# A change to a kernel

A Trainium2 kernel in raw Bass. Each change is traced through the code before it is run; then its result is given, and at the end why.

## The inputs

From the reference program:

~~~python
D_MODEL = 1024
BATCH = 1
SEQ = 1024
DEPTH = 1
CHUNK = 64
POOL_WIDTH = 1024
POOL_WINDOWS = (2, 4, 8, 16)
POOL_GROUPS = len(POOL_WINDOWS)
POOL_GROUP_WIDTH = POOL_WIDTH // POOL_GROUPS
HGRN_WIDTH = 1024
HGRN_EXPAND = 128
HGRN_HEADS = HGRN_WIDTH // HGRN_EXPAND
HGRN_HEAD_V = HGRN_WIDTH // HGRN_HEADS
MIX_WIDTH = POOL_WIDTH + HGRN_WIDTH
IN_WIDTH = 2 * POOL_WIDTH + 4 * HGRN_WIDTH
EPS = 1e-6
MIX_WIDTH_2 = D_MODEL
HEAD_DIM = 64
ATTN_WIDTH = MIX_WIDTH_2 // 2
ATTN_HEADS = ATTN_WIDTH // HEAD_DIM
SGU_WIDTH = MIX_WIDTH_2 - ATTN_WIDTH
SGU_GROUP_DIM = 64
SGU_GROUPS = SGU_WIDTH // SGU_GROUP_DIM
SGU_CHUNK = 128
DILATED_PATTERNS = ((128, 1), (512, 4), (2048, 16))
BLOCK_Q = 128
ROPE_THETA = 500000.0
ROT_DIM = HEAD_DIM // 4
ROT_HALF = ROT_DIM // 2
D_FF = ((8 * D_MODEL // 3 + 255) // 256) * 256
IN_PROJ_WIDTH = 3 * ATTN_WIDTH + 2 * SGU_WIDTH
RMS_EPS = 1e-6
LN_EPS = 1e-5
_drawn_inputs = setup_inputs
def setup_inputs(seed=0):
    out = dict(first_inputs(seed))
    for name, value in second_inputs(seed + 1).items():
        if name != "x":
            out[name + "_2"] = value
    return out
def setup_inputs(seed=0):
    import zlib
    import numpy as np
    out = dict(_drawn_inputs(seed))
    spreads = {}
    factors = {'ada_b': 3.178,
     'pool_scale': 12.975,
     'hgrn_norm_w': 10.055,
     'sgu_ln_gain_2': 6.401,
     'sgu_ln_bias_2': 35.819}
    for name, (base, spread) in spreads.items():
        noise = np.random.default_rng([zlib.crc32(name.encode()), seed]).standard_normal(out[name].shape)
        drawn = base * np.exp(spread * noise) if base else spread * noise
        out[name] = __import__('jax').numpy.asarray(drawn.astype(out[name].dtype))
    for name, factor in factors.items():
        out[name] = (out[name] * factor).astype(out[name].dtype)
    return out
~~~

## The kernel

This version passes the check below. Parts that the changes do not touch are left out, as marked.

~~~python
import math
from contextlib import ExitStack
import numpy as np
import concourse.bass as bass
import concourse.mybir as mybir
F32 = mybir.dt.float32
F32R = mybir.dt.float32r
I32 = mybir.dt.int32
ACT = mybir.ActivationFunctionType
ALU = mybir.AluOpType
AX = mybir.AxisListType
P = 128
D = 1024
S = 1024
KT = D // P
NT = S // P
HALF = 512
PAGE = 1024
HEADS = 8
# ... lines 20 to 23 left out
GROUPS = 4
# ... lines 25 to 42 left out
VEC = [("ada_b", 24), ("norm_pre_w", 8), ("pool_scale", 8), ("hgrn_lower_bounds", 8),
       ("hgrn_norm_w", 1), ("pre_mix_norm_2", 8), ("attn_out_norm_2", 4), ("sgu_out_norm_2", 4),
       ("pre_ffn_norm_2", 8), ("sgu_b_spatial_2", 8)]
VROW, VROWS = {}, 0
for _name, _n in VEC:
    VROW[_name] = VROWS
    VROWS += _n
U_HGRN = 0
U_POOL = U_HGRN + 4 * HEADS
U_OUT = U_POOL + 4 * GROUPS
U_IN2 = U_OUT
U_OUT2 = U_IN2 + 20
U_DOWN = U_OUT2
RAW = 4
# ... lines 57 to 59 left out
OUT = {name: a + 1 for a, name in enumerate(("U2", "U3", "C22", "U4", "C21", "C11", "C12"))}
READ_BY = {"S2": "U2", "S1": "U4", "S3": "U3", "A22": "C21", "A12": "C11", "S4": "C12"}
W_SLOT = {"A11": 0, "S2": 1, "S1": 2, "A12": 3, "S3": 4, "A22": 5, "S4": 6}
X_OF = {"A11": "B11", "S2": "T2", "S1": "T1", "S3": "T3", "A22": "T4", "A12": "B21", "S4": "B22"}
BANK_OF = {name: b for b, name in enumerate(FIRST_PRODUCTS)}
# ... lines 65 to 68 left out
D_OP = {name: a for a, name in enumerate(DOWN)}
# ... lines 70 to 84 left out
O_TAIL = 2
O_BASE = 8
O_LANDED = {"B11": (0, 1), "T2": (0, 2), "T4": (0, 3), "T3": (2, 1), "T1": (2, 2), "B22": (4, 1), "B21": (6, 1)}
# ... lines 88 to 94 stand in the diff
O_S1, O_S2, O_S4 = 4, 12, 34
O_C = {"X": 0, "U2": 4, "U3": 8, "C22": 12, "U4": 16, "C21": 20, "C12": 24, "C11": 28}
O_BANKS = {2: None, 3: "U2", 4: "C22", 5: "C21", 6: "C12"}
# ... lines 98 to 102 left out
Q_POOL = {"T3": 0, "T2": QJ, "T1": 2 * QJ, "S3": 3 * QJ, "S1": 4 * QJ, "T4": 5 * QJ, "S4": 6 * QJ}
# ... lines 104 to 118 left out
C_U, C_G, C_Q, C_F, C_V, C_GH = 0, 8, 16, 24, 32, 40
IN2_BLOCKS = [0, 4, 1, 2, 3]
B_IQ, B_IK, B_IV, B_IU, B_IVS = [IN2_BLOCKS.index(_b) for _b in range(5)]
# ... lines 122 to 128 left out
X_BANKS = 7
KEEP_WARM = 44
ACC_OPS = KT + 1
CHUNK_BUFS = 4
# ... lines 133 to 138 left out
def program(nc, ap):
    ctx = ExitStack()
    with ctx:
        def sb(name, shape, dt=F32):
            return ctx.enter_context(nc.sbuf_tensor(name, shape, dt))
# ... lines 144 to 155 left out
        arena = sb("arena", [P, 27 * PAGE])
        arena_at = nc.sbuf_base - 27 * PAGE * 4
        ident = sb("ident", [P, P])
        ones = sb("ones", [P, P])
# ... lines 160 to 162 left out
        psum = ctx.enter_context(nc.psum_tensor("psum", [P, 8, HALF], F32))
# ... lines 164 to 169 left out
        def page(i, n=1):
            return arena[:, i * PAGE:(i + n) * PAGE]
        def tiles(i, n=NT):
            return page(i, n).rearrange("p (t c) -> p t c", c=PAGE)
# ... lines 174 to 179 left out
        silu_c = st[:, 0:8]
        c_col = silu_c
# ... lines 182 to 185 left out
        lb_tmp = st[:, 48:56]
        ss = st[:, 56:72]
# ... lines 188 to 199 left out
        X0 = 0
        ADA = 8
        ACC = 26
        GATE_W = 25
        VECS, SQUARES = 20, 21
# ... lines 205 to 217 left out
        chunk_w = lambda c: page(ADA + 2 * (c % CHUNK_BUFS), 2).rearrange("p (k c) -> p k c", c=2 * P)
# ... lines 219 to 222 left out
        first_raw_k = lambda s: (first_raw if s < 2 else w_raw)[:, s, :].rearrange("p (k c) -> p k c", c=P)
        gate_part = [page(GATE_W)[:, h * HALF:(h + 1) * HALF] for h in range(2)]
        acc_mm = psum[:, X_BANKS, P:P + 2 * KT]
# ... lines 226 to 311 left out
        raw_in = [sem(f"raw_in{i}") for i in range(RAW)]
        w_rounded, w_ready, w_used = sem("w_rounded"), sem("w_ready"), sem("w_used")
        c_in, const_in, vec_in, pos_in, row_in = sem("c_in"), sem("const_in"), sem("vec_in"), sem("pos_in"), sem("row_in")
        x_in = [sem(f"x_in{t}") for t in range(NT)]
        ada_in = [sem(f"ada_in{i}") for i in range(4)]
        gate_in, gate_acc = [sem(f"gate_in{h}") for h in range(2)], sem("gate_acc")
        ones_set, silu_done, ada_acc, mod_mm, mod_done = (sem("ones_set"), sem("silu_done"), sem("ada_acc"),
                                                          sem("mod_mm"), sem("mod_done"))
        lb_step = sem("lb_step")
        ss_done, ms_done, sqrt_done, rstd_done = sem("ss_done"), sem("ms_done"), sem("sqrt_done"), sem("rstd_done")
        xn_done, tr_full, hi_done, lo_done = sem("xn_done"), sem("tr_full"), sem("hi_done"), sem("lo_done")
# ... lines 323 to 343 left out
        mean_done, var_done, lnorm = sem("mean_done"), sem("var_done"), sem("lnorm")
# ... lines 345 to 359 left out
        b_in = [(s_, 64) for s_ in ada_in] + [(bias_in, 16), (freq_in, FREQ_BASE + 16)]
        b22_taken, t_sum, t_rounded = sem("b22_taken"), sem("t_sum"), sem("t_rounded")
        x_ready = {"T1": sem("t1_ready"), "T2": sem("t2_ready"), "T3": sem("t3_ready"), "T4": sem("t4_ready"),
# ... lines 363 to 365 left out
        tw_in, tw_done, tw_sent = spat_in, s0_done, freq_in
        ob_in = [(c_in, 16), (const_in, 32), (vec_in, 16 * len(VEC)), (gate_in[0], 16 * (KT + 1)), (rc_in, 16), (pw_in, 32), (pos_in, 16)]
        qb_in = {"B11": (c_in, 112), "B12": (const_in, 128), "B22": (rc_in, 48), "B21": (vec_in, 16 * len(VEC) + 64)}
# ... lines 369 to 376 left out
        def landed_b(name, j):
            q, turn = O_LANDED[name]
            s_, base = ob_in[q + (j // 4 if name != "B21" else 0)]
            return s_, base + (32 * turn if name != "B21" else 64)
# ... lines 381 to 383 left out
        w_in_fm, gate_fm, up_fm = fm(ap["w_in"]), fm(ap["w_gate_2"]), fm(ap["w_up_2"])
# ... lines 385 to 389 left out
        def _(sp):
            ada_v = ap["ada_w"][0].rearrange("(k p) n -> k p n", p=P)
            ada_c = ap["ada_w"][0].rearrange("(k p) (a f c) -> a f p k c", p=P, a=3, c=P)
            def load_chunk(c):
                for a in range(2):
                    sp.dma_start(chunk_w(c)[:, :, a * P:(a + 1) * P], ada_c[a][c]).then_inc(ada_in[c % 4], 16)
            def load_x0(t):
                sp.dma_start(tiles(X0)[:, t, :], ap["x"][0, t * P:(t + 1) * P, :]).then_inc(x_in[t], 16)
            def slot_fm(s):
                return w_raw[:, s, :].rearrange("p (k c) -> p k c", c=P)
            def slot_tm(s):
# ... lines 401 to 429 stand in the diff
                load(s, slot_fm(s), w_in_fm[1 + (C_F, C_GH)[s]])
            sp.dma_start(lvl_mask[:], ap["k_level_mask"]).then_inc(const_in, 16)
            sp.dma_start(pos.bitcast(I32), ap["positions_2"][0].rearrange("(t p) -> p t", p=P), allow_slow_non_contiguous=True).then_inc(pos_in, 16)
            def load_head(h, slots=range(4)):
                for s in slots:
                    sp.wait_ge(w_ready, 4 * h + s - 3)
                    load(s, slot_fm(s), w_in_fm[h + (C_F, C_GH, C_V, C_Q)[s]])
            def load_t(h):
                for name in T_NAMES:
                    b = T_OF[name]
                    sp.dma_start(t_page[name], out_w[int(b[1] == "1")][int(b[2] == "2")][:, bass.ds(2 * h, 2), :]).then_inc(tw_in, 16)
            def store_t(h):
                sp.wait_ge(tw_done, 4 * h + 4)
                for name in T_NAMES:
# ... lines 444 to 460 stand in the diff
                if m >= 2:
                    sp.wait_ge(gate_acc, m - 1)
# ... lines 463 to 469 left out
            for i, g in enumerate(G_ORDER):
                for s in range(4):
                    sp.wait_ge(w_ready, U_POOL + 4 * i + s - 3)
                    load(s, slot_fm(s), w_in_fm[2 * g + s // 2 + (C_U, C_G)[s % 2]])
                    if (i, s) == (2, 2):
                        sp.wait_ge(task_full, TASKS * (HEADS - 1) + TASK_O)
# ... lines 476 to 481 left out
            sp.wait_ge(w_used, U_OUT)
            for j in range(0, OJ, 2):
                load_out("B11", j)
            for name in ("T3", "B22"):
                for j in range(0, OJ, 2):
                    load_out(name, j)
            for j in range(0, OJ, 2):
                sp.wait_ge(ob_lo, O_BASE + j + 2)
                load_out("T2", j)
            for j in range(0, OJ, 2):
                sp.wait_ge(ob_lo, O_BASE + OJ + j + 2)
                load_out("T1", j)
# ... lines 494 to 496 left out
            for j in range(0, OJ, 2):
                sp.wait_ge(ob_lo, O_BASE + 2 * OJ + j + 2)
                load_out("T4", j)
            sp.wait_ge(o_ssum, O_BASE + O_POOL["S4"] + OJ)
            for t in T_ORDER:
                sp.dma_start(XO[:, t, :], ap["x"][0, t * P:(t + 1) * P, :]).then_inc(x_in[t], 16)
            sp.wait_ge(o_step, ON - 4)
            for b, blk in enumerate(IN2_BLOCKS):
                for s in range(4):
                    sp.wait_ge(w_ready, U_IN2 + 4 * b + s - 3)
                    load(s, slot_tm(s), w_in2_tm[blk][s])
            sp.wait_ge(w_ready, U_DOWN)
            sp.wait_ge(w_used, U_DOWN)
            for name in ("B12", "B22", "B11", "B21"):
                sp.dma_start(q_tile[name], out2_w[int(name[1] == "1")][int(name[2] == "2")]).then_inc(qb_in[name][0], 16)
            def load_x(t):
                sp.dma_start(XR[:, t, :], x_mid[0][t]).then_inc(x_in[t], 16)
            sp.wait_ge(spilled[0], 16 * NT)
            sp.wait_ge(tr_full, T_BASE[3] + 4)
# ... lines 516 to 590 left out
            for n in range(6, DN):
# ... lines 592 to 598 left out
                if n in (59, 70):
# ... lines 600 to 602 left out
                    for t in range(4):
                        sp.dma_start(x[:, t, :], x_mid[1][t0 + t]).then_inc(x_in[t0 + t], 16)
            for a, t in enumerate(range(NT)):
# ... lines 606 to 609 left out
        def _(pool):
            unit_scale = ones[:].rearrange("p (a n) -> p a n", a=1).to_broadcast([P, KT, P])
            def split(u, s, landed, after, by_act=0):
                c = s % 2
                raw = w_raw[:, s, :]
                pool.wait_ge(raw_in[s], landed)
                if after is not None:
                    pool.wait_ge(*after)
                pool.tensor_tensor(w_hi[:, c, :].rearrange("p (a n) -> p a n", n=P), raw.rearrange("p (a n) -> p a n", n=P),
                                   unit_scale, ALU.mult).then_inc(w_rounded, 1)
                pool.wait_ge(w_rounded, u + (2 * KT - 3 - by_act))
                pool.tensor_tensor(w_lo[:, c, :], raw, w_hi[:, c, :].bitcast(F32), ALU.subtract).then_inc(w_ready, 1)
            TT = pool.tensor_tensor
            for s in range(4):
                pool.wait_ge(raw_in[s], 16)
# ... lines 625 to 631 left out
                pool.wait_ge(w_rounded, 2 * k + 2)
                x = TT(first_lo[:, :, at], w_raw[:, 2:4, at], first_hi[:, :, at].bitcast(F32), ALU.subtract)
                x.then_inc(first_ready, 1) if k < KT - 1 else x.then_inc(w_ready, 2)
# ... lines 635 to 652 stand in the diff
                A11, A12, A21, A22 = [o_raw[x][j] for x in ("A11", "A12", "A21", "A22")]
                if name == "S3":
                    out, x, y, op = o_raw["S3"][j], A21, A11, ALU.subtract
# ... lines 656 to 667 left out
            pool.wait_ge(w_used, U_OUT)
            pool.wait_ge(o_done, HEADS)
# ... lines 670 to 691 left out
            for s in range(4):
                split(U_IN2 + 4 + s, s, 16 * (U_IN2 // 4) + 32, (w_used, U_IN2 + (1, 2, 5, 6)[s]), 4)
            with pool.Fori(U_IN2 // 4 + 2, U_DOWN // 4) as i:
                for s in range(4):
                    split(4 * i + s, s, 16 * i + 16, (w_used, 4 * i + s - 1), 4)
            def q_sum(name, j):
                A11, A12, A21, A22, S3 = [q_raw[x][:, j, :] for x in ("A11", "A12", "A21", "A22", "S3")]
                B11, B12, B22, B21, T2, T1 = [q_tile[x][:, j, :] for x in ("B11", "B12", "B22", "B21", "T2", "T1")]
                if name == "T3":
                    out, x, y, op = B12, B12, B22, ALU.subtract
                elif name == "T2":
                    pool.wait_ge(o_ssum, Q_POOL0 + Q_POOL["T3"] + j + 1)
                    out, x, y, op = T2, B11, B12, ALU.subtract
                elif name == "T1":
                    pool.wait_ge(o_ssum, Q_POOL0 + Q_POOL["T2"] + j + 1)
                    out, x, y, op = T1, B22, T2, ALU.subtract
# ... lines 708 to 714 left out
                elif name == "T4":
                    pool.wait_ge(ob_lo, Q_BLO + j + 1)
                    pool.wait_ge(o_ssum, Q_POOL0 + Q_POOL["T1"] + j + 1)
# ... lines 718 to 746 left out
            for s in range(2):
                pool.wait_ge(raw_in[s], 16 * (U_DOWN // 4 + 1))
            pool.wait_ge(tr_full, T_BASE[4])
# ... lines 750 to 761 left out
            for q, name in enumerate(FIRST_PRODUCTS):
                if q == 4:
                    pool.wait_ge(tr_full, T_BASE[4] + KT)
# ... lines 765 to 773 left out
            for k in range(4):
                pool.wait_ge(t_rounded, 12 + k + 1)
                TT(x_lo["T4"][:, k, :], r21[:, k, :], x_hi["T4"][:, k, :].bitcast(F32), ALU.subtract).then_inc(x_ready["T4"], 1)
# ... lines 777 to 790 left out
        def _(pe):
# ... lines 792 to 814 left out
            def transposes(n, src, order=range(KT), ready=None):
                ring = T_SLOTS[n]
                for a, k in enumerate(order):
# ... lines 818 to 824 left out
                    mm.then_inc(tr_full, 1)
# ... lines 826 to 828 left out
            def transpose_half(n, half, ks, src=None):
                for k in ks:
# ... lines 831 to 836 left out
                    mm.then_inc(tr_full, 1)
# ... lines 838 to 848 left out
            x0 = tiles(X0)
            def x_transposes(half):
                for k in range(KT):
# ... lines 852 to 854 left out
                    for a in range(4):
                        t = 4 * half + a
# ... lines 857 to 874 stand in the diff
            def first_k(u, half, k):
                wh, wl = [x[:, k * P:(k + 1) * P] for x in first_weights(u)]
# ... lines 877 to 881 left out
            pe.wait_ge(ones_set, 1)
            for _ in range(KEEP_WARM):
                pe.matmul(psum[:, X_BANKS, 0:P], ones[:], ones[:], start=True, stop=True)
            pe.wait_ge(const_in, 16)
            pe.wait_ge(xn_done, 4)
# ... lines 887 to 895 stand in the diff
                fm_unit(j % 2, out).then_inc(w_used, 1)
            def blocks128(x, i):
# ... lines 898 to 947 left out
            def task_ms(h):
                pe.wait_ge(sq_done, h + 1)
                for half in range(2):
                    mm = pe.matmul(psum[:, 4 + half, :], ones[:], page(B_SQ)[:, half * HALF:(half + 1) * HALF], start=True, stop=True)
# ... lines 952 to 977 left out
            for k in range(KT):
# ... lines 979 to 986 left out
                for u in range(3):
                    for half in range(2):
                        mm = first_k(u, half, k)
                    if k == KT - 1:
                        mm.then_inc(w_used, 1)
                first_k(3, 0, k)
            pe.wait_ge(mod_done, 2 * KT + 1)
            for k in range(KT):
                mm = first_k(3, 1, k)
            mm.then_inc(w_used, 1)
            def gate_rows():
# ... lines 998 to 1001 left out
                mm.then_inc(mod_mm, 1)
            def z_half(it, j, half):
# ... lines 1004 to 1009 left out
                if half:
                    mm.then_inc(w_used, 1)
# ... lines 1012 to 1014 left out
            def pool_slot(g, j):
                if j % 2 == 0:
                    pe.wait_ge(pu_done, 2 * g + j // 2) if g or j else pe.wait_ge(vt_done, HEADS)
                else:
                    pe.wait_ge(pg_done, 2 * g + j // 2) if g or j > 1 else pe.wait_ge(q_done, HEADS)
# ... lines 1020 to 1022 left out
            def pool_mix(g):
# ... lines 1024 to 1027 left out
                for dt in range(2):
                    if g:
                        pe.wait_ge(pmix_done, 2 * g + dt - 1)
                    else:
                        pe.wait_ge(o1_done if dt == 0 else ln_done, HEADS)
                    if g == GROUPS - 2 and dt == 1:
                        pe.wait_ge(mod_done, 2 * KT + 2)
# ... lines 1035 to 1040 left out
            def pool_half(j, half):
# ... lines 1042 to 1045 left out
                if half:
                    mm.then_inc(w_used, 1)
# ... lines 1048 to 1189 left out
            def q_transpose(k):
                for t in range(NT):
                    mm = pe.transpose(blocks128(two_banks(Q_SLOT[k]), t), (att_o, u_b)[k // 4][:, t, (k % 4) * P:(k % 4 + 1) * P], ident[:])
                mm.then_inc(tr_full, 1)
# ... lines 1194 to 1249 left out
            def b_transpose(k):
                if k >= 2:
                    pe.wait_ge(x_ready["B22"], k - 1)
                for e in range(2):
# ... lines 1254 to 1256 left out
                    mm.then_inc(tr_full, 1)
# ... lines 1258 to 1288 left out
            def gu_pair(i):
                for q, name in enumerate(PRODUCTS):
# ... lines 1291 to 1298 left out
            with pe.Fori(1, FT) as i:
# ... lines 1300 to 1331 left out
        def _(act):
            A = act.activation
            def copy(out, in_):
                return A(out, in_, ACT.Copy)
# ... lines 1336 to 1345 stand in the diff
            def take_hi(n, mul=None, order=range(KT)):
                for a, k in enumerate(order):
                    act.wait_ge(tr_full, T_BASE[n] + a + 1)
# ... lines 1349 to 1353 left out
            def take_hi_half(n, half, mul):
                for k in range(KT):
                    act.wait_ge(tr_full, T_BASE[n] + KT * (1 - half) + k + 1)
                    A(h_hi[:, k, half * HALF:(half + 1) * HALF], psum[:, half_bank(n, half) + k % 4, :], ACT.Identity,
                      scale=mul(k)).then_inc(hi_done, 1)
            def x_square(i, t):
                act.wait_ge(x_in[t], 16)
                if i:
                    act.wait_ge(ss_done, i)
                A(page(SQUARES), tiles(X0)[:, t, :], ACT.Square, accum_out=ss[:, t:t + 1]).then_inc(ss_done, 1)
            def x_root(half):
                act.wait_ge(ms_done, M_NORM[1 - half] + 1)
                q = ms[:, 4 * half:4 * half + 4]
                A(q, q, ACT.Sqrt).then_inc(sqrt_done, 1)
            def xt_copy(half, k):
                i = x_turn(half, k)
                act.wait_ge(tr_full, i + 1)
                copy(spare_lo[:, k, half * HALF:(half + 1) * HALF], psum[:, i % X_BANKS, :]).then_inc(xt_act, 1)
            def first_round(k):
# ... lines 1373 to 1383 stand in the diff
            act.wait_ge(rstd_done, 2)
            for t in (2, 3):
                A(tiles(X0)[:, t, :], tiles(X0)[:, t, :], ACT.Identity, scale=rstd[:, t:t + 1]).then_inc(xn_done, 1)
# ... lines 1387 to 1390 left out
            for s in range(4):
                act.wait_ge(raw_in[s], 16)
            first_round(0)
            first_round(1)
            for k in range(KT):
                act.wait_ge(mod_done, 2 * k + 3)
# ... lines 1397 to 1407 left out
            A(lb_tmp, lb_tmp, ACT.Exp).then_inc(silu_done, 1)
# ... lines 1409 to 1416 left out
            def front(it, z0):
                act.wait_ge(w_used, z0 + 1)
# ... lines 1419 to 1421 left out
            def gate_sig(it):
                act.wait_ge(w_used, 4 * it + 2)
# ... lines 1424 to 1432 left out
            def take_q(it, z0, slot=1):
                act.wait_ge(w_used, z0 + 4)
# ... lines 1435 to 1437 left out
            def take_v(it, z0, slot=0):
                act.wait_ge(w_used, z0 + 3)
# ... lines 1440 to 1453 left out
            def o_squares(h):
                act.wait_ge(task_full, TASKS * h + TASK_O)
                A(page(B_SQ), two_banks(3), ACT.Square).then_inc(sq_done, 1)
# ... lines 1457 to 1487 left out
            def pool_in(g, j):
                act.wait_ge(w_used, U_POOL + 4 * g + j + 1)
# ... lines 1490 to 1497 left out
            act.wait_ge(fc_done, HEADS)
# ... lines 1499 to 1524 left out
            def take_b11(mul, ks):
                for k in ks:
                    act.wait_ge(tr_full, T_BASE[4] + k + 1)
# ... lines 1528 to 1530 left out
            def take_b22(mul):
                take_p1(0, 0)
                act.wait_ge(spilled_a, 16 * 4)
                for k in range(4):
                    act.wait_ge(tr_full, T_BASE[4] + KT + 2 * k + 2)
# ... lines 1536 to 1542 left out
                for k in range(4):
                    act.wait_ge(t_sum, 4 * k + 4)
                    copy(x_hi["T4"][:, k, :], r21[:, k, :]).then_inc(t_rounded, 1)
# ... lines 1546 to 1556 left out
            def out_square(name, t, i, col_, e=0):
# ... lines 1558 to 1560 left out
                A((page(24)[:, 0:HALF], JUNK3)[e], o_c[name][:, t, :], ACT.Square, accum_out=ss[:, col_:col_ + 1]).then_inc(ysq_done, 1)
            def out_root(r, e=0):
                act.wait_ge(ms_done, M_RES[e] + r + 1)
                q = ms_pair[r % 2][:, (2 if r in (2, 5) else 0):(2 if r in (0, 3) else 4)]
                A(q, q, ACT.Sqrt).then_inc(sqrt_done, 1)
# ... lines 1566 to 1569 left out
            def out_x(pair, e=0):
                x = (XO, XR)[e]
                for a, t in enumerate(PAIRS[pair]):
                    act.wait_ge(res_done, NT * e + 2 * pair + a + 1)
                    act.wait_ge(ss_done, (NT, 32)[e] + 2 * pair + a)
                    A(page(25), x[:, t, :], ACT.Square, accum_out=ss[:, t:t + 1]).then_inc(ss_done, 1)
                    act.dma_start(x_mid[e][t], x[:, t, :]).then_inc(spilled_a if e and pair < 2 else spilled[e], 16)
            act.wait_ge(w_used, U_OUT)
            act.wait_ge(w_ready, U_OUT)
            act.wait_ge(o_done, HEADS)
# ... lines 1580 to 1604 left out
            def in2_round(s):
# ... lines 1606 to 1609 left out
                act.wait_ge(raw_in[s], 16 * (U_IN2 // 4) + 16)
# ... lines 1611 to 1628 left out
            act.wait_ge(tr_full, T_BASE[2])
            act.wait_ge(ss_done, 16)
# ... lines 1631 to 1641 left out
            def gelu(b, dst, kw):
                for a, t in enumerate(T_ORDER):
                    if a < NT - 1:
                        act.wait_ge(in2_full, 7 * b + a + 1)
                    else:
                        act.wait_ge(w_used, U_IN2 + 4 * b + 4)
                    A(dst[:, t, :], psum[:, t, :], ACT.Gelu, **kw(t)).then_inc(in2_free, 1)
            gelu(B_IVS, vs_b, lambda t: {"accum_out": sums[:, t:t + 1]})
# ... lines 1650 to 1656 stand in the diff
            act.wait_ge(spat_full, 1)
            copy(page(SPAT_T), two_banks(0)).then_inc(spat_tr, 1)
            take_hi(2)
# ... lines 1660 to 1666 left out
            def mix_square(x, i, t, col_):
                act.wait_ge(ss_done, 16 + i)
                A(JUNK3, x[:, t, :], ACT.Square, accum_out=ss[:, col_:col_ + 1]).then_inc(ss_done, 1)
            for n in range(N + 2):
                if n >= 2:
                    pt_copy(n - 2)
                if n < N:
                    w = (n // AH + 1) * P
                    act.wait_ge(s_moved, n + 1)
                    A(probs[n % 4][:, 0:w], probs[n % 4][:, 0:w], ACT.Exp, scale=-1.0, bias=neg_max[:, n % 8:n % 8 + 1],
                      accum_out=den_[:, n:n + 1]).then_inc(p_done, 1)
# ... lines 1678 to 1688 left out
            def q_raw_copy(k):
                act.wait_ge(tr_full, T_BASE[3] + Q_ORDER.index(k) + 1)
                A(spare[:, k, :], two_banks(Q_SLOT[k]), ACT.Identity, scale=cols[:, VROW["attn_out_norm_2"] + k:VROW["attn_out_norm_2"] + k + 1]).then_inc(hi_done, 2)
# ... lines 1692 to 1702 left out
            def q_hi_b(n, name, j):
                if n >= 4:
                    act.wait_ge(o_step, Q_STEP + n - 3)
                x = {"P7": "T3", "P6": "T2", "P5": "T1", "P4": "T4"}.get(name)
# ... lines 1707 to 1767 left out
            def round_next(i, par, name):
                if name == "A11":
                    for u in range(2):
                        act.wait_ge(raw_in[2 * (1 - par) + u], 8 * i + (16 * (U_DOWN // 4 + 1) + 8 * par))
# ... lines 1772 to 1778 left out
            def round_b(n):
# ... lines 1780 to 1782 left out
                elif name == "P1" and j < 8:
                    act.wait_ge(raw_in[j // 2], 16 * (U_DOWN // 4 + FT // 2 + 1))
# ... lines 1785 to 1817 left out
            def square(y, t, col_, ready, i):
                act.wait_ge(sums_out, OUT0 + ready)
                act.wait_ge(ysq_done, 32 + i)
                A(h_lo[:, 7, 0:HALF], y[:, t, :], ACT.Square, accum_out=ss[:, col_:col_ + 1]).then_inc(ysq_done, 1)
            def token_root(i, t):
                act.wait_ge(ms_done, M_RES[2] + i + 1)
                A(ms[:, t:t + 1], ms[:, t:t + 1], ACT.Sqrt).then_inc(sqrt_done, 1)
# ... lines 1825 to 1842 left out
        def _(dve):
# ... lines 1844 to 1853 left out
            def take_lo(n, mul=None, order=range(KT)):
                for a, k in enumerate(order):
# ... lines 1856 to 1868 left out
            dve.memset(ones[:], 1.0).then_inc(ones_set, 1)
            def small_vectors():
                dve.wait_ge(mod_mm, 1)
                dve.tensor_copy(cols[:], psum[:, X_BANKS, 0:VROWS]).then_inc(mod_done, 1)
                dve.wait_ge(mod_done, 1)
            def lower_bounds():
                TT(lb_tmp, col("hgrn_lower_bounds", 0, 8), col("hgrn_lower_bounds", 0, 8), ALU.subtract).then_inc(lb_step, 1)
                dve.wait_ge(silu_done, 2)
                dve.reciprocal(lb, lb_tmp).then_inc(lb_step, 1)
                dve.wait_ge(lb_step, 2)
                TT(lb_tmp, lb_tmp, lb, ALU.mult).then_inc(lb_step, 1)
                dve.wait_ge(lb_step, 3)
# ... lines 1881 to 1888 stand in the diff
                dve.reciprocal(rstd[:, 4 * half:4 * half + 4], ms[:, 4 * half:4 * half + 4]).then_inc(rstd_done, 1)
                dve.wait_ge(rstd_done, M_NORM[1 - half] + 1)
            def x_scale(t):
                TS(tiles(X0)[:, t, :], tiles(X0)[:, t, :], rstd[:, t:t + 1], None, ALU.mult).then_inc(xn_done, 1)
            def xt_copy(half, k):
                i = x_turn(half, k)
# ... lines 1895 to 1901 stand in the diff
                    acc = chunk_acc(c, k % 2)
                    if k < 2:
                        TS(acc, w[:, k, :], silu_c[:, k:k + 1], None, ALU.mult).then_inc(ada_acc, 1)
                    else:
                        dve.wait_ge(ada_acc, base + k - 1)
                        STT(acc, w[:, k, :], silu_c[:, k:k + 1], acc, ALU.mult, ALU.add).then_inc(ada_acc, 1)
                dve.wait_ge(ada_acc, base + KT)
                TT(chunk_acc(c, 0), chunk_acc(c, 0), chunk_acc(c, 1), ALU.add).then_inc(ada_acc, 1)
            def chunk_shift(c):
                dve.wait_ge(mod_mm, c + 2)
                by_chunk = lambda x: x.rearrange("p (a k) -> p k a", a=2)[:, c, :]
                TT(by_chunk(mod), acc_mm[:, 2 * c:2 * c + 2], by_chunk(col("ada_b", 0, 16)), ALU.add).then_inc(mod_done, 1)
                dve.wait_ge(mod_done, 2 * c + 2)
                STT(mul_a[:, c:c + 1], mod[:, 8 + c:9 + c], 1.0, col("norm_pre_w", c), ALU.add, ALU.mult).then_inc(mod_done, 1)
# ... lines 1916 to 1938 stand in the diff
                chunk_shift(k)
                if k + 1 < KT:
                    chunk_sum(k + 1)
# ... lines 1942 to 1945 left out
            def gate_g(it):
                dve.wait_ge(gsig_done, it + 1)
                m = arena[:, bass.ds((MIX + 8 + it) * PAGE, PAGE)]
# ... lines 1949 to 1957 left out
            def decay_sums(it):
                dve.wait_ge(lf_done, it + 1)
                for c in range(NT):
                    x = dve.tensor_tensor_scan(b_chunks[:, c, :], ones[:], b_chunks[:, c, :], 0.0, ALU.mult, ALU.add)
# ... lines 1962 to 2108 left out
            def gate_sum(m):
# ... lines 2110 to 2114 left out
                if k == 0:
                    TS(acc, gate_part[h], silu_c[:, 0:1], None, ALU.mult).then_inc(gate_acc, 1)
                elif k < KT:
                    STT(acc, gate_part[h], silu_c[:, k:k + 1], acc, ALU.mult, ALU.add).then_inc(gate_acc, 1)
                else:
                    TT(acc[0:1, :], acc[0:1, :], gate_part[h][0:1, :], ALU.add).then_inc(gate_acc, 1)
            def gate_rows():
                dve.wait_ge(mod_mm, KT + 2)
                dve.wait_ge(row_in, 32)
                TT(gate_row, two_banks(3), page(NPOST), ALU.mult).then_inc(mod_done, 1)
# ... lines 2125 to 2148 left out
            def take_b22(mul):
                for k in range(4):
                    b12, b22 = [psum[:, 4 + (2 * k + e) % 4, :] for e in range(2)]
                    dve.wait_ge(tr_full, T_BASE[4] + KT + 2 * k + 2)
# ... lines 2153 to 2193 left out
            def first_half(t0, n_sq, e=0):
                dve.wait_ge(ysq_done, 16 * e + n_sq)
                TS(ms_half0[:, t0:t0 + 4], ss[:, t0:t0 + 4], 1.0 / D, EPS, ALU.mult, ALU.add).then_inc(sum_done, 1)
            def out_ms(r, y, x, e=0):
# ... lines 2198 to 2203 left out
                if x is not None:
                    dve.wait_ge(ss_done, (NT, 32)[e] + 2 * x + 2)
# ... lines 2206 to 2208 left out
            def out_rstd(r, y, x, e=0):
# ... lines 2210 to 2217 left out
                if y is not None:
                    for a, t in enumerate(PAIRS[y]):
                        dve.wait_ge(x_in[t], 16 * (e + 2))
                        dve.wait_ge(ycp_done, 16 * e + 8 * (y // 2) + 4 + 2 * (y % 2) + a + 1)
                        STT(X[:, t, :], Y[:, t, :], rs[:, a:a + 1], X[:, t, :], ALU.mult, ALU.add).then_inc(res_done, 1)
            dve.wait_ge(o_done, HEADS)
# ... lines 2224 to 2284 left out
            dve.wait_ge(tr_full, T_BASE[2])
# ... lines 2286 to 2313 left out
            rstep(TS(ang2, ang, math.pi / 2, None, ALU.add))
            wrapped(ang2)
            assert steps_r[0] == ROPE_STEPS
# ... lines 2317 to 2323 stand in the diff
                    x = TS(vs_b[:, t, :], vs_b[:, t, :], mean[:, t:t + 1], rstd[:, t:t + 1], ALU.add, ALU.mult)
                x.then_inc(lnorm, 1)
                dve.wait_ge(lnorm, 1)
# ... lines 2327 to 2330 left out
            def in2_copy(b, dst, scale):
                if b == 0:
                    dve.wait_ge(spilled[0], 16 * NT)
                for a, t in enumerate(T_ORDER):
                    if a < NT - 1:
                        dve.wait_ge(in2_full, 7 * b + a + 1)
                    else:
                        dve.wait_ge(w_used, U_IN2 + 4 * b + 4)
# ... lines 2339 to 2362 left out
            def spatial(g):
                dve.wait_ge(sgu_full, g + 1)
                ug = u_b[:, :, g * DH:(g + 1) * DH]
                STT(ug, psum[:, 1 + 2 * (g % 2), :].rearrange("p (t c) -> p t c", c=DH), col("sgu_b_spatial_2", g), ug,
# ... lines 2367 to 2380 left out
            for n in range(AH * NT):
# ... lines 2382 to 2392 left out
                if n == N_SGU_NORM - 2:
                    dve.wait_ge(ss_done, 16 + NT)
# ... lines 2395 to 2401 left out
            def q_raw_copy(k):
                dve.wait_ge(tr_full, T_BASE[3] + Q_ORDER.index(k) + 1)
                TS(spare[:, k, :], two_banks(Q_SLOT[k]), cols[:, VROW["attn_out_norm_2"] + k:VROW["attn_out_norm_2"] + k + 1], None, ALU.mult).then_inc(lo_done, 2)
# ... lines 2405 to 2439 left out
            dve.wait_ge(ss_done, 16 + 2 * NT)
# ... lines 2441 to 2508 left out
            def sum_next(i, par, name):
                A11, A12, A21, A22 = [a_raw(x, 1 - par) for x in ("A11", "A12", "A21", "A22")]
                if name == "S1":
                    for u in range(2):
                        dve.wait_ge(raw_in[2 * (1 - par) + u], 8 * i + (16 * (U_DOWN // 4 + 1) + 8 * par))
# ... lines 2514 to 2518 left out
                dve.wait_ge(gw_ready, NPR * i + (order.index(name) + 1))
# ... lines 2520 to 2730 left out
~~~

## The check

Each version is built for the chip and then run in the instruction-level simulator with its race detector on. The run must end, and the outputs must be finite and agree with the reference within bounds. A version can fail by a data race, a semaphore race, a deadlock, NaN or inf, wrong values, a read of memory that it has not written, or a refusal by the build. The simulator fills memory that was never written with NaN and refuses most reads of bytes that still belong to an earlier tile. The race detector takes semaphore waits and drains, with what follows from them, as order. Queue order serves between TensorE's matmuls and transposes, except in the row-tile case below; on another engine it does not order a compute instruction's write after an earlier compute instruction's read, whatever the distance. It also counts as data races, when nothing orders them, two engines on one PSUM bank and 32-partition quadrant, reads included; two matmuls from different row tiles of one tiling mode into one bank and quadrant; and two Pool instructions in which different Q7 cores both read or both write the same 16 partitions, the cores being counted from each operand's start partition. A wait on an engine's compute instruction covers its earlier compute instructions. Most reads of SBUF or PSUM bytes last written under another tensor's name are refused, padding included.

## Change 1, to the kernel above

~~~diff
--- before.py
+++ after.py
@@ -88,7 +88,8 @@
 O_TILE = {"P1": "B11", "P7": "T3", "P6": "T2", "P5": "T1", "P4": "T4", "P3": "B22", "P2": "B21"}
 T_GROUPS = OJ // 2
 T_NAMES = ["T3", "T2", "T1", "T4"]
-T_PAGES = {"T3": 0, "T2": 13, "T1": 14, "T4": 15}
+T_PAGES = {"T3": 0, "T2": 26, "T1": 14, "T4": 15}
+T_HEAD = 2
 T_OF = {"T3": "B12", "T2": "B11", "T1": "B22", "T4": "B21"}
 S0_BASE, SPAT_BASE, FREQ_BASE = 4 * T_GROUPS, 64 * T_GROUPS, 64 * T_GROUPS
 O_POOL = {"S3": 0, "S1": OJ, "S2": 2 * OJ, "S4": 3 * OJ}
@@ -401,29 +402,20 @@
                 return w_raw[:, s, :].rearrange("p (k c) -> p k c", c=HALF)
             def load(s, dst, src):
                 sp.dma_start(dst, src).then_inc(raw_in[s], 16)
+            sp.dma_start(c_col, ap["c"].rearrange("a (k p) -> p (a k)", p=P), allow_slow_non_contiguous=True).then_inc(c_in, 16)
             for t in (4, 6, 0, 2):
                 load_x0(t)
-            sp.dma_start(c_col, ap["c"].rearrange("a (k p) -> p (a k)", p=P), allow_slow_non_contiguous=True).then_inc(c_in, 16)
-            for name, n in VEC:
-                r = VROW[name]
-                src = ap[name]
-                src = src[0] if len(src.shape) > 2 else src
-                if name == "sgu_b_spatial_2":
-                    flat = src
-                else:
-                    flat = src.rearrange("a (r c) -> (a r) c", c=P)
-                sp.dma_start(arena[r:r + n, VECS * PAGE:VECS * PAGE + P], flat).then_inc(vec_in, 16)
-            for c in range(3):
+            load_chunk(0)
+            for s, c in enumerate((C_F, C_GH, C_V, C_Q)):
+                load(s, first_raw_k(s)[:, 0:KT // 2, :], w_in_fm[c][:, 0:KT // 2, :])
+            for c in range(1, 3):
                 load_chunk(c)
             for s, c in enumerate((C_F, C_GH, C_V, C_Q)):
                 sp.wait_ge(raw_in[s], 16)
                 sp.dma_start(first_raw_k(s)[:, KT // 2:, :], w_in_fm[c][:, KT // 2:, :]).then_inc(lnrow_in, 16)
             load_chunk(3)
             for c in range(CHUNK_BUFS, KT):
-                if c == CHUNK_BUFS:
-                    sp.wait_ge(mod_mm, 2)
-                else:
-                    sp.wait_ge(ada_acc, ACC_OPS * (c - CHUNK_BUFS))
+                sp.wait_ge(ada_acc, ACC_OPS * (c - CHUNK_BUFS + 1))
                 load_chunk(c)
             for s in range(2):
                 sp.wait_ge(first_ready, 1)
@@ -444,17 +436,17 @@
                     sp.dma_start(out_t[name][:, bass.ds(2 * h, 2), :], t_page[name]).then_inc(tw_sent, 16)
                 sp.wait_ge(tw_sent, 64 * h + 64)
             load_head(1, range(2, 4))
-            sp.wait_ge(ada_acc, ACC_OPS * (KT - 1))
-            sp.wait_ge(tr_full, 2 * KT)
+            for h in range(2, T_HEAD + 1):
+                load_head(h)
             load_t(0)
-            with sp.Fori(2, T_GROUPS + 1) as h:
-                load_head(h)
-                store_t(h - 2)
-                load_t(h - 1)
-            load_head(T_GROUPS + 1, range(1))
+            with sp.Fori(1, T_GROUPS) as i:
+                load_head(i + T_HEAD)
+                store_t(i - 1)
+                load_t(i)
+            load_head(T_GROUPS + T_HEAD, range(1))
             store_t(T_GROUPS - 1)
-            load_head(T_GROUPS + 1, range(1, 4))
-            with sp.Fori(T_GROUPS + 2, HEADS) as h:
+            load_head(T_GROUPS + T_HEAD, range(1, 4))
+            for h in range(T_GROUPS + T_HEAD + 1, HEADS):
                 load_head(h)
             def load_gate(m):
                 k, h = m // 2, m % 2
@@ -635,18 +627,21 @@
             pool.wait_ge(ones_set, 1)
             def t_sum_ahead(i, name):
                 if name == "T3":
-                    pool.wait_ge(tw_in, 64 * i)
+                    pool.wait_ge(tw_in, 64 * i + 64)
                 else:
-                    pool.wait_ge(tw_done, 4 * i - 4 + T_NAMES.index(name))
+                    pool.wait_ge(tw_done, 4 * i + T_NAMES.index(name))
                 x, y = {"T3": ("T3", "T1"), "T2": ("T2", "T3"), "T1": ("T1", "T2"), "T4": ("T2", "T4")}[name]
                 x, y = t_page[x], t_page[y]
                 TT(t_page[name], x, y, ALU.subtract).then_inc(tw_done, 1)
-            with pool.Fori(1, T_GROUPS + 1) as i:
+            with pool.Fori(1, T_HEAD) as i:
                 for s in range(4):
                     split(4 * i + s, s, 16 * i + 16, (w_used, 4 * i + s - 1))
+            with pool.Fori(0, T_GROUPS) as i:
+                for s in range(4):
+                    split(4 * i + (4 * T_HEAD + s), s, 16 * i + 16 * (T_HEAD + 1), (w_used, 4 * i + (4 * T_HEAD + s - 1)))
                     for name in (["T3"], ["T2"], ["T1", "T4"], [])[s]:
                         t_sum_ahead(i, name)
-            with pool.Fori(T_GROUPS + 1, U_OUT // 4) as i:
+            with pool.Fori(T_GROUPS + T_HEAD, U_OUT // 4) as i:
                 for s in range(4):
                     split(4 * i + s, s, 16 * i + 16, (w_used, 4 * i + s - 1))
             def a_sum(name, j):
@@ -857,18 +852,10 @@
                         mm = pe.transpose(psum[:, i % X_BANKS, a * P:(a + 1) * P], x0[:, t, k * P:(k + 1) * P], ident[:])
                     mm.then_inc(tr_full, 1)
             def chunk_sums(c):
-                pe.wait_ge(ada_acc, ACC_OPS * c)
-                pe.wait_ge(mod_done, 2 * c)
+                pe.wait_ge(ada_acc, ACC_OPS * (c + 1))
+                pe.wait_ge(mod_done, max(2 * c, 1))
                 for a in range(2):
                     mm = pe.matmul(acc_mm[:, 2 * c + a:2 * c + a + 1], chunk_acc(c, 0)[:, a * P:(a + 1) * P], ones[:, 0:1], start=True, stop=True)
-                mm.then_inc(mod_mm, 1)
-            def first_chunk_sums():
-                pe.wait_ge(ada_in[0], 32)
-                pe.wait_ge(silu_done, 1)
-                pe.wait_ge(mod_done, 1)
-                for a in range(2):
-                    for k in range(KT):
-                        mm = pe.matmul(acc_mm[:, a:a + 1], chunk_w(0)[:, k, a * P:(a + 1) * P], silu_c[:, k:k + 1], start=(k == 0), stop=(k == KT - 1))
                 mm.then_inc(mod_mm, 1)
             def first_weights(u):
                 return [x[:, u % 2, :] for x in ((w_hi, w_lo) if u < 2 else (first_hi, first_lo))]
@@ -887,9 +874,9 @@
             x_transposes(1)
             pe.wait_ge(vec_in, 16 * len(VEC))
             pe.transpose(psum[:, X_BANKS, 0:VROWS], arena[0:VROWS, VECS * PAGE:VECS * PAGE + P], ident[0:VROWS, 0:VROWS]).then_inc(mod_mm, 1)
-            first_chunk_sums()
             pe.wait_ge(xn_done, NT)
             x_transposes(0)
+            chunk_sums(0)
             V, KD, ATTN, SST = page(B_V), page(B_KD), page(B_ATT), page(B_S)
             def z_unit(u, j, out):
                 pe.wait_ge(w_ready, u + 1)
@@ -1336,10 +1323,19 @@
             for t in (5, 7, 1, 3):
                 act.dma_start(tiles(X0)[:, t, :], ap["x"][0, t * P:(t + 1) * P, :]).then_inc(x_in[t], 16)
             act.dma_start(ident[:], ap["k_ident"]).then_inc(const_in, 16)
-            for s, c in enumerate((C_F, C_GH, C_V, C_Q)):
-                act.dma_start(first_raw_k(s)[:, 0:KT // 2, :], w_in_fm[c][:, 0:KT // 2, :]).then_inc(raw_in[s], 16)
+            for name, n in VEC:
+                r = VROW[name]
+                src = ap[name]
+                src = src[0] if len(src.shape) > 2 else src
+                if name == "sgu_b_spatial_2":
+                    flat = src
+                else:
+                    flat = src.rearrange("a (r c) -> (a r) c", c=P)
+                act.dma_start(arena[r:r + n, VECS * PAGE:VECS * PAGE + P], flat).then_inc(vec_in, 16)
             act.wait_ge(c_in, 16)
             A(silu_c, c_col, ACT.Silu).then_inc(silu_done, 1)
+            act.wait_ge(ones_set, 1)
+            A(lb_tmp, ones[:, 0:8], ACT.Sqrt)
             def root(m):
                 act.wait_ge(ms_done, m + 1)
                 A(ms, ms, ACT.Sqrt).then_inc(sqrt_done, 1)
@@ -1373,11 +1369,11 @@
                 at = slice(k * P, (k + 1) * P)
                 copy(w_hi[:, :, at], first_raw[:, :, at]).then_inc(w_rounded, 1)
                 copy(first_hi[:, :, at], w_raw[:, 2:4, at]).then_inc(w_rounded, 1)
-            for i, t in enumerate((4, 5, 6, 7)):
+            for i, t in enumerate((4, 5)):
                 x_square(i, t)
             x_root(1)
-            for i, t in enumerate((0, 1, 2, 3)):
-                x_square(4 + i, t)
+            for i, t in enumerate((0, 1)):
+                x_square(2 + i, t)
             x_root(0)
             for k in (1, 3):
                 xt_copy(1, k)
@@ -1650,7 +1646,7 @@
             act.wait_ge(mean_done, 1)
             for t in range(NT):
                 if t:
-                    act.wait_ge(var_done, t)
+                    act.wait_ge(var_done, 4 + t)
                 A(JUNK3, vs_b[:, t, :], ACT.Square, bias=mean[:, t:t + 1], accum_out=ss[:, t:t + 1]).then_inc(var_done, 1)
             root(M_LN)
             gelu(B_IU, u_b, lambda t: {})
@@ -1881,8 +1877,14 @@
                 TT(lb, lb_tmp, lb_tmp, ALU.subtract).then_inc(lb_step, 1)
                 dve.wait_ge(lb_step, 4)
                 TS(one_lb, lb, -1.0, 1.0, ALU.mult, ALU.add).then_inc(lb_step, 1)
+            def x_square(i, t):
+                dve.wait_ge(x_in[t], 16)
+                if i >= 2:
+                    dve.wait_ge(var_done, i - 1)
+                dve.tensor_tensor_reduce(page(16 + i % 2), tiles(X0)[:, t, :], tiles(X0)[:, t, :], 1.0, 0.0, ALU.mult, ALU.add, ss[:, t:t + 1]).then_inc(var_done, 1)
             def x_stats(half):
-                dve.wait_ge(ss_done, 4 * (2 - half))
+                dve.wait_ge(ss_done, 2 * (2 - half))
+                dve.wait_ge(var_done, 2 * (2 - half))
                 TS(ms[:, 4 * half:4 * half + 4], ss[:, 4 * half:4 * half + 4], 1.0 / D, EPS, ALU.mult, ALU.add).then_inc(ms_done, 1)
             def x_rstd(half):
                 dve.wait_ge(sqrt_done, M_NORM[1 - half] + 1)
@@ -1895,7 +1897,7 @@
                 dve.wait_ge(tr_full, i + 1)
                 dve.tensor_copy(spare_lo[:, k, half * HALF:(half + 1) * HALF], psum[:, i % X_BANKS, :]).then_inc(xt_dve, 1)
             def chunk_sum(c):
-                base = ACC_OPS * (c - 1)
+                base = ACC_OPS * c
                 dve.wait_ge(ada_in[c % 4], 32 * (c // 4 + 1))
                 w = chunk_w(c)
                 for k in range(KT):
@@ -1916,23 +1918,28 @@
             def low_part(k):
                 dve.wait_ge(hi_done, 2 * k + 2)
                 TT(h_lo[:, k, :], page(WHOLE[k % 2]), h_hi[:, k, :].bitcast(F32), ALU.subtract).then_inc(lo_done, 2)
+            for i, t in enumerate((6, 7)):
+                x_square(i, t)
             x_stats(1)
             x_rstd(1)
             for t in (4, 5, 6, 7):
                 x_scale(t)
+            for i, t in enumerate((2, 3)):
+                x_square(2 + i, t)
             x_stats(0)
             for k in (0, 2):
                 xt_copy(1, k)
-            small_vectors()
             x_rstd(0)
             for t in (0, 1):
                 x_scale(t)
             for k in (4, 6):
                 xt_copy(1, k)
+            small_vectors()
+            dve.wait_ge(silu_done, 1)
+            chunk_sum(0)
             chunk_shift(0)
             for k in (1, 3, 5, 7):
                 xt_copy(0, k)
-            dve.wait_ge(silu_done, 1)
             chunk_sum(1)
             low_part(0)
             for k in range(1, KT):
@@ -2317,7 +2324,7 @@
             def vs_norm():
                 dve.wait_ge(in2_free, NT * (B_IVS + 1))
                 TS(mean, sums, -1.0 / ATT, None, ALU.mult).then_inc(mean_done, 1)
-                dve.wait_ge(var_done, NT)
+                dve.wait_ge(var_done, 4 + NT)
                 stats(M_LN, ss[:, 0:8], ATT, LN_EPS)
                 dve.wait_ge(lnrow_in, 96)
                 for t in range(NT):
~~~

### Trace

1. The hunks, in order.
 - Constants: `T_PAGES["T2"]` goes from arena page 13 to 26; new `T_HEAD = 2`.
 - SP start: `c` moves first. The `VEC` loads leave this queue, and the first halves of head 0's weights come onto it (`raw_in`). Chunk reloads now wait `ACC_OPS * (c - CHUNK_BUFS + 1)`.
 - SP heads: the waits on `ada_acc` and `tr_full` before `load_t(0)` go, and T groups run two heads late.
 - Pool: T sums move to heads 2 onward; `tw_in`/`tw_done` thresholds shift.
 - PE: `first_chunk_sums` goes, `chunk_sums` counts from chunk 0, and `chunk_sums(0)` follows `x_transposes(0)`.
 - ACT start: `VEC` loads arrive and a Sqrt into `lb_tmp` is added.
 - ACT squares: tiles 4, 5, 0, 1 only, instead of all eight (`ss_done`).
 - ACT layer norm: `var_done` wait becomes `4 + t`.
 - DVE: `x_square` on tiles 6, 7, 2, 3 (pages 16/17, `var_done`), `x_stats` waits, `chunk_sum` base, reordered start, `4 + NT` in `vs_norm`.

2. T2 on page 26. The arena has 27 pages, so 26 is in bounds. It is `ACC`. Can `load_t(0)` overwrite it while chunk sums are read? `load_head(2)` at s = 3 waits `w_ready >= 4*2+3-3 = 8`. The eighth `w_ready` comes from Pool's split of unit 7, which waits `(w_used, 6)`. PE reaches `w_used` 6 only after `pe.wait_ge(mod_done, 2 * KT + 1)`, so after `chunk_shift(7)`, `chunk_sums(7)` and all x transposes. Pages 0, 14, 15 and 26 are free of chunk and X0 readers by then, which closes it for the removed waits. Whether a head buffer `B_*` lies on page 26 is in lines left out.

3. T group loops, taking `T_GROUPS` = 4 as an example (`OJ` is left out). SP: head 2, `load_t(0)`; i=1: head 3, store 0, load 1; i=3: head 5, store 2, load 3; then head 6 slot 0, store 3, the rest of head 6, head 7. Pool: head 1, then heads 2..5 with i = 0..3, then 6 onward. At i=0 T3 waits `tw_in` 64, given by `load_t(0)`; T2, T1 and T4 wait `tw_done` 1, 2, 3. At i=3 T3 waits 256, and the sums end at `tw_done` 16 = `4*3+4`. Head 3's slot 3 load waits `w_ready` 12, reached after group 0's sums, whose load is already issued. No cycle. `load_head(6, range(1, 4))` follows `wait_ge(tw_sent, 256)`, so head 6's gate cannot come in before the T pages are read out.

4. SP start. `load(s, first_raw_k(s)...)` gives each `raw_in[s]` its 16, as ACT's DMA did. The second halves still wait that 16. Chunk 4 waits `ada_acc >= 9`; `chunk_sum(0)` makes nine increments (eight products and one add), so buffer 0 has been read. Chunk 7 waits 36, after `chunk_sum(3)`. Correct.

5. Chunk sums. `chunk_sum(c)` base is `9c` and PE waits `9(c+1)`. For c = 0 PE also waits `mod_done >= 1`, after `small_vectors` read bank 7, so its matmul into `acc_mm` in the same bank does not collide. DVE then waits `mod_mm` 2 in `chunk_shift(0)`; PE supplies 1 from the vector transpose and 2 from `chunk_sums(0)`. The placement of `chunk_acc(0, ...)` is left out.

6. Could `chunk_sums(0)` behind `x_transposes(0)` block DVE? The ring has 7 banks. If `x_turn` counts half 1 as turns 0..7, turns 8..14 need turns 1..7 freed. DVE copies `(1, 0)`, `(1, 2)`, `(1, 4)`, `(1, 6)` before `small_vectors`. Turn 15 needs turn 8, that is `(0, 0)`, which DVE's list `(1, 3, 5, 7)` leaves to ACT. No cycle is seen in the printed lines.

7. ACT's added Sqrt writes `lb_tmp` with no increment, and DVE later overwrites `lb_tmp`. DVE has waited `sqrt_done` in `x_rstd(1)`, set by a later ACT instruction, which covers the earlier one. Its source `ones` is guarded by `ones_set`. Columns 48:56 do not meet `ss` at 56:72.

8. DVE squares. i=0, 1 write pages 16, 17; i=2 waits `var_done` 1 before page 16; i=3 waits 2 before page 17. `x_stats(1)` needs `ss_done` 2 and `var_done` 2: tiles 4, 5 and 6, 7 are done. `x_stats(0)` needs 4 and 4. The in-place scales come after those waits; ACT's scales of tiles 2, 3 wait `rstd_done` 2, after DVE's reads. The operands are fp32 in SBUF at one start partition. Other tenants of pages 16/17 are left out.

9. `var_done` now carries 4 from the start. The ACT wait becomes `4 + t` and the DVE wait `4 + NT`; both match.

10. `ss_done` loses four increments. Do its later waits follow? Before, the ACT squares gave 8 = `NT`. Now `x_square` runs with i = 0, 1, 2, 3 only, so it gives 4. The next printed user is `out_x(pair, e=0)`:
 `act.wait_ge(ss_done, (NT, 32)[e] + 2 * pair + a)`.
 With pair 0 and a 0 this is `ss_done >= 8`, and it stands before the ACT Square that would increment it. The value is 4.

11. Could something else supply the missing four? The printed incrementers are `x_square`, `out_x` and `mix_square`. The old totals close exactly: 8 from x, 8 from `out_x` at e=0 giving `act.wait_ge(ss_done, 16)`, then `16 + i` over 16 mix squares up to 32, the base at e=1. An unseen source of four is not consistent with that ledger, and no added line of the diff increments `ss_done`. DVE's x squares go to `var_done`. The `(NT, 32)` bases, and the DVE wait `(NT, 32)[e] + 2 * x + 2`, are unchanged.

12. Consequence: ACT stops at the first `out_x` of the first residual with `ss_done` at 4. DVE waits for at least 10 in its statistics, and the later stages starve. The engine's own later instructions are the only producers, so no schedule escapes.

13. Ranking. The `ss_done` shortfall is certain on every schedule. Page 26, page 16/17 and `chunk_acc` sharing are only possible faults, in unseen lines; the visible orderings around them close. The `var_done` ledger was carried forward by 4 but the `ss_done` ledger was not carried back by 4. The forecast is a hang at ACT's first `out_x` wait.

Verdict before the run: it deadlocks (chance of passing: 4 in 100).

### Result

The version deadlocked.

~~~text
DeadlockException: Deadlock detected!
simulate(): machine quiescent with 20 timeline(s) still parked — deadlock:
  core 0 I-1140: parked on SemWait { wait: SyncWait { sync_type: semaphore, id: 188, ant_name: Some("sp_hi"), wait_mode: sem_ge_imm, wait_value: Some(100), wait_reg: None }, receive_overhead_ns: 35 }
  core 0 I-11865: parked on SemWait { wait: SyncWait { sync_type: semaphore, id: 188, ant_name: Some("sp_hi"), wait_mode: sem_ge_imm, wait_value: Some(99), wait_reg: None }, receive_overhead_ns: 7 }
  core 0 I-369: parked on SemWait { wait: SyncWait { sync_type: semaphore, id: 190, ant_name: Some("yb_full"), wait_mode: sem_ge_imm, wait_value: Some(52), wait_reg: None }, receive_overhead_ns: 0 }
[cut]
~~~

## Trying a fix

Steps 10 to 12 found this: `ss_done` stays at 4 before `out_x`. The printed waits, `sp_hi` 100 and 99 and `yb_full` 52, are likely its starved dependants; the message is cut. ACT's four squares must supply eight counts, since later bases, some likely unseen, assume `NT`.

~~~diff
--- before.py
+++ after.py
@@ -1356,6 +1356,6 @@
                 act.wait_ge(x_in[t], 16)
                 if i:
-                    act.wait_ge(ss_done, i)
-                A(page(SQUARES), tiles(X0)[:, t, :], ACT.Square, accum_out=ss[:, t:t + 1]).then_inc(ss_done, 1)
+                    act.wait_ge(ss_done, 2 * i)
+                A(page(SQUARES), tiles(X0)[:, t, :], ACT.Square, accum_out=ss[:, t:t + 1]).then_inc(ss_done, 2)
             def x_root(half):
                 act.wait_ge(ms_done, M_NORM[1 - half] + 1)
@@ -1884,5 +1884,5 @@
                 dve.tensor_tensor_reduce(page(16 + i % 2), tiles(X0)[:, t, :], tiles(X0)[:, t, :], 1.0, 0.0, ALU.mult, ALU.add, ss[:, t:t + 1]).then_inc(var_done, 1)
             def x_stats(half):
-                dve.wait_ge(ss_done, 2 * (2 - half))
+                dve.wait_ge(ss_done, 4 * (2 - half))
                 dve.wait_ge(var_done, 2 * (2 - half))
                 TS(ms[:, 4 * half:4 * half + 4], ss[:, 4 * half:4 * half + 4], 1.0 / D, EPS, ALU.mult, ALU.add).then_inc(ms_done, 1)
~~~

Four ACT squares with an increment of 2 bring `ss_done` to 8 = `NT`, so the first `out_x` passes and the bases 16 and 32 hold again. Within ACT each square waits `2 * i`, and `x_stats` waits 4 and 8, both reached after the right pair. The risk is a second fault that the hang hid, such as a tenant of pages 16, 17 or 26 in lines left out, or an unseen user of `ada_acc` or `var_done`. Chance of passing: 85 in 100.

The patched version passed the check.

The pass confirms that the missing `ss_done` counts were the fault, and that pages 16, 17 and 26 bring none the check finds; the patched version was not run on a chip. The patch cures it, adds no wait and gives up nothing of the change. "ACT's four squares must supply eight counts" is too strong: lowering every later `ss_done` threshold by four would also serve. The link to `sp_hi` and `yb_full` is a guess at left-out lines.

## Why change 1 failed

The deciding rule is in the code: a `wait_ge` above all reachable increments never passes. Before the change, eight ACT squares at 1 each reached `NT` ahead of the first `out_x`, which protected that wait. A chip would hang too, since the Trainium skill's page on debugging hangs lists unsatisfiable semaphore waits as a cause.

The trace in hindsight. The forecast was right. Steps 10 to 12 decided it, and they hold on recounting, as does the ledger of 8, 16 and 32 in step 11.

Step 3 rested on an example `T_GROUPS` of 4, and step 6 on a supposed `x_turn` numbering. Steps 2, 5 and 8 left the tenants of page 26, the place of `chunk_acc` and pages 16/17 to unseen lines. The patched version keeps all of these unchanged, so the check finds no fault in them. The message confirms a deadlock, but its printed part does not show the `ss_done` wait; the pass after a patch that touches only `ss_done` counts and waits bears the cause out.

To carry over. When work moves from one engine to another and signals a different semaphore, total the increments of both semaphores. Check every later absolute threshold on the one that lost increments as well as on the one that gained them.
